# A change to a kernel

A Trainium2 kernel in raw Bass. Each change is traced through the code before it is run; then its result is given, and at the end why.

## The inputs

From the reference program:

~~~python
D_MODEL = 2048
BATCH = 1
SEQ = 256
DEPTH = 1
DEC_BATCH = 8
DEC_SEQ = 1
PAST_LEN = 1024
PAGE_SIZE = 128
N_HEADS = 8
HEAD_DIM = 64
V_DIM = 2 * HEAD_DIM
ATTN_QK = N_HEADS * 2 * HEAD_DIM
ATTN_WIDTH = N_HEADS * V_DIM
D_CONV = 1024
CONV_WIDTH = 3
D_FF = 5632
ROPE_THETA = 500000.0
ROT_DIM = HEAD_DIM // 4
Q_BLOCK = 128
LN_EPS = 1e-5
NEG_INF = -1e30
DEEPNORM_ALPHA = (2.0 * DEPTH) ** 0.25
DEEPNORM_BETA = (8.0 * DEPTH) ** -0.25
SPLIT_SIZES = (ATTN_QK, ATTN_QK, ATTN_WIDTH, D_CONV, D_CONV, D_CONV, D_MODEL, D_MODEL)
SPLIT_OFFSETS = [int(o) for o in np.cumsum(SPLIT_SIZES)[:-1]]
D_IN = int(sum(SPLIT_SIZES))
kernel_name = 'hybrid_diffattn_shortconv_macaron_deepnorm_step'
_drawn_inputs = setup_inputs
def setup_inputs(seed: int = 0) -> dict:
    key = jax.random.key(seed)
    ks = jax.random.split(key, 24)
    n_pages = PAST_LEN // PAGE_SIZE
    n_used = DEC_BATCH * n_pages
    n_pool = n_used + (n_used + 3) // 4
    def nrm(k, shape, scale):
        return jax.random.normal(k, shape, jnp.float32) * scale
    return {
        'x_prompt': nrm(ks[0], (BATCH, SEQ, D_MODEL), 1.0),
        'x_sample': nrm(ks[1], (DEC_BATCH, DEC_SEQ, D_MODEL), 1.0),
        'cache_k': nrm(ks[2], (DEPTH, n_pool, PAGE_SIZE, N_HEADS, V_DIM), 1.0),
        'cache_v': nrm(ks[3], (DEPTH, n_pool, PAGE_SIZE, N_HEADS, V_DIM), 1.0),
        'state_conv': nrm(ks[4], (DEPTH, DEC_BATCH, CONV_WIDTH - 1, D_CONV), 1.0),
        'page_table': jax.random.permutation(ks[5], n_pool)[:n_used].reshape(DEC_BATCH, n_pages).astype(jnp.int32),
        'ln_g': 1.0 + nrm(ks[6], (DEPTH, 3, D_MODEL), 0.02),
        'ln_b': nrm(ks[7], (DEPTH, 3, D_MODEL), 0.02),
        'ffn1_w_gate': nrm(ks[8], (DEPTH, D_MODEL, D_FF), D_MODEL ** -0.5),
        'ffn1_w_up': nrm(ks[9], (DEPTH, D_MODEL, D_FF), D_MODEL ** -0.5),
        'ffn1_w_down': nrm(ks[10], (DEPTH, D_FF, D_MODEL), D_FF ** -0.5 * DEEPNORM_BETA),
        'w_in': nrm(ks[11], (DEPTH, D_MODEL, D_IN), D_MODEL ** -0.5),
        'conv_w': nrm(ks[12], (DEPTH, CONV_WIDTH, D_CONV), CONV_WIDTH ** -0.5),
        'lambda_q1': nrm(ks[13], (DEPTH, HEAD_DIM), 0.1),
        'lambda_k1': nrm(ks[14], (DEPTH, HEAD_DIM), 0.1),
        'lambda_q2': nrm(ks[15], (DEPTH, HEAD_DIM), 0.1),
        'lambda_k2': nrm(ks[16], (DEPTH, HEAD_DIM), 0.1),
        'subln_g': 1.0 + nrm(ks[17], (DEPTH, V_DIM), 0.02),
        'w_attn_out': nrm(ks[18], (DEPTH, ATTN_WIDTH, D_MODEL), ATTN_WIDTH ** -0.5 * DEEPNORM_BETA),
        'w_conv_out': nrm(ks[19], (DEPTH, D_CONV, D_MODEL), D_CONV ** -0.5 * DEEPNORM_BETA),
        'w_o': nrm(ks[20], (DEPTH, D_MODEL, D_MODEL), D_MODEL ** -0.5 * DEEPNORM_BETA),
        'ffn2_w_gate': nrm(ks[21], (DEPTH, D_MODEL, D_FF), D_MODEL ** -0.5),
        'ffn2_w_up': nrm(ks[22], (DEPTH, D_MODEL, D_FF), D_MODEL ** -0.5),
        'ffn2_w_down': nrm(ks[23], (DEPTH, D_FF, D_MODEL), D_FF ** -0.5 * DEEPNORM_BETA),
    }
def setup_inputs(seed=0):
    import zlib
    import numpy as np
    out = dict(_drawn_inputs(seed))
    spreads = {}
    factors = {'lambda_q1': 7.841, 'lambda_k1': 8.0, 'lambda_q2': 7.725, 'lambda_k2': 8.0, 'subln_g': 8.0}
    for name, (base, spread) in spreads.items():
        noise = np.random.default_rng([zlib.crc32(name.encode()), seed]).standard_normal(out[name].shape)
        drawn = base * np.exp(spread * noise) if base else spread * noise
        out[name] = __import__('jax').numpy.asarray(drawn.astype(out[name].dtype))
    for name, factor in factors.items():
        out[name] = (out[name] * factor).astype(out[name].dtype)
    return out
~~~

## The kernel

This version passes the check below. Parts that the changes do not touch are left out, as marked.

~~~python
import itertools
from contextlib import ExitStack, contextmanager
import numpy as np
import concourse.bass as bass
from concourse import mybir
ALU = mybir.AluOpType
ACT = mybir.ActivationFunctionType
F32 = mybir.dt.float32
F32R = mybir.dt.float32r
I32 = mybir.dt.int32
AX = mybir.AxisListType.X
P = 128
D = 2048
T = 256
B = 8
N = T + B
F = 5632
HEADS, HD, VD = 8, 64, 128
DC = 1024
PAGE, PAGES = 128, 8
DT, FT, AT = D // P, F // P, DC // P
# ... lines 22 to 35 left out
ROWS = B * AT
# ... lines 37 to 40 left out
SLOTS = PAGES + 1
PT = 2
PAGE_SLOTS = 9
SEQS = 4
GROUPS = B // SEQS
# ... lines 46 to 68 left out
class Progress:
# ... lines 70 to 75 left out
    def steps(self, chunks):
        return ((self.split, 2 * chunks), *((slot, 16 * 2 * chunks // RING) for slot in self.landed),
# ... lines 78 to 82 left out
def program(nc, a, out):
    with ExitStack() as ctx:
        def sem(name):
            return ctx.enter_context(nc.semaphore(name))
# ... lines 87 to 96 left out
        TILE = N * 4
# ... lines 98 to 126 left out
        conv_state = at("conv_state", [P, AT, B, 2])
        rope_cs = at("rope_cs", [ROWS, 2, ROT])
        subln = at("subln", [P, 1])
        page_ids = at("page_ids", [1, 2, B * PAGES], I32)
# ... lines 131 to 167 left out
        scores = at("scores", [P, B, SLOTS, 2 * HEADS])
        s_sums = at("s_sums", [P, DC], F32, area)
        kv_at = (top + 31) // 32 * 32
        kv_ring = at("kv_ring", [P, PAGE_SLOTS, DC])
        m_hi = shifted("m_hi", [P, DT, N], F32R, kv_at)
        m_lo = shifted("m_lo", [P, DT, N], F32R, kv_at + DT * TILE)
        assert 2 * DT * TILE <= PAGE_SLOTS * DC * 4
# ... lines 175 to 177 left out
        z_k = shifted("z_k", [P, AT, N], F32, zk_at)
# ... lines 179 to 191 left out
        q_bcast = at("q_bcast", [P, SEQS, DC], F32, g_at + DT * TILE - SEQS * DC * 4)
# ... lines 193 to 211 left out
        conv_t = at("conv_t", [P, 3, AT, B], F32, ln_at)
        conv_new = at("conv_new", [P, AT, B, 2], F32, ln_at + 768)
        v_new = at("v_new", [P, HEADS, B], F32, ln_at + 1280)
        o_new = at("o_new", [P, HEADS, B], F32, ln_at + 1536)
# ... lines 216 to 221 left out
        o_sqs = at("o_sqs", [P, HEADS * B], F32, ln_at + 5696)
# ... lines 223 to 244 left out
        out_of = [sem("out_of_banks0"), sem("out_of_banks1")]
        x_hi_ready = sem("x_hi_ready")
        x_ready = sem("x_ready")
        h_hi_ready = sem("h_hi_ready")
        h_ready = sem("h_ready")
        dve_step = sem("dve_step")
        lam_prod_ready = sem("lam_prod_ready")
        lam_sum = sem("lam_sum")
        lam_exp = sem("lam_exp")
        ln_first = sem("ln_first")
        ln_first_sum = sem("ln_first_sum")
        ln_shifted = sem("ln_shifted")
        ln_squared = sem("ln_squared")
        ln_partial = sem("ln_partial")
        ln_sums = sem("ln_sums")
        ln_mean = sem("ln_mean")
        ln_mean_sq = sem("ln_mean_sq")
        ln_inverse = sem("ln_inverse")
        ln_spread = sem("ln_spread")
        ln_centred = sem("ln_centred")
        ln_var = sem("ln_var")
        ln_std = sem("ln_std")
        ln_scaled = sem("ln_scaled")
        ln_out = sem("ln_out")
        y_from_act = sem("y_from_act")
        y_from_dve = sem("y_from_dve")
        y_from_pool = sem("y_from_pool")
        ln_mean_copied = sem("ln_mean_copied")
        raw_hi_ready = sem("raw_hi_ready")
        raw_ready = sem("raw_ready")
        first_scaled = sem("first_scaled")
        first_out = sem("first_out")
        first_up = sem("first_up")
        cols_ready = sem("cols_ready")
        turned = sem("turned")
        tok_ready = sem("tok_ready")
        roped = sem("roped")
        s_roped = sem("s_roped")
        rot_in = sem("rot_in")
        rot_cs_in = sem("rot_cs_in")
        rot_back = sem("rot_back")
        new_scored = sem("new_scored")
        v_new_ready = sem("v_new_ready")
        q_stored = sem("q_stored")
# ... lines 289 to 294 stand in the diff
        sc_masked = sem("sc_masked")
        sc_max = sem("sc_max")
        sc_exp = sem("sc_exp")
        at_ready = sem("at_ready")
        at_turned = sem("at_turned")
        att_ready = sem("att_ready")
        pv_done = sem("pv_done")
        o_ready = sem("o_ready")
        o_std = sem("o_std")
        o_normed = sem("o_normed")
        o_turned = sem("o_turned")
        o_kept = sem("o_kept")
        conv_done = sem("conv_done")
        conv_new_ready = sem("conv_new_ready")
        conv_hi = sem("conv_hi")
        yc_ready = sem("yc_ready")
        ss_max1 = sem("ss_max1")
        ss_turned = sem("ss_turned")
        ss_diag = sem("ss_diag")
        ss_bcast = sem("ss_bcast")
        ss_shift = sem("ss_shift")
        ss_exp = sem("ss_exp")
        ss_sums = sem("ss_sums")
        ss_den = sem("ss_den")
        ss_attn = sem("ss_attn")
        ss_hi = sem("ss_hi")
        ss_split = sem("ss_split")
        new_bcast = sem("new_bcast")
        o_new_ready = sem("o_new_ready")
        sums_kept = sem("sums_kept")
        sums_ready = sem("sums_ready")
        by_head = sem("by_head")
        seqs_out = sem("seqs_out")
        os_square = sem("os_square")
        os_sumsq = sem("os_sumsq")
        os_std = sem("os_std")
        o_scaled = sem("o_scaled")
        o_hi_ready = sem("o_hi_ready")
        o_split = sem("o_split")
        m_sum = sem("m_sum")
        m_hi_ready = sem("m_hi_ready")
        m_ready = sem("m_ready")
        kv_stored = sem("kv_stored")
        k_sample_stored = sem("k_sample_stored")
        k_prompt_stored = sem("k_prompt_stored")
        conv_stored = sem("conv_stored")
        y_stored = sem("y_stored")
        q_scratch = nc.dram_tensor("q_scratch", [B, DC], F32, kind="Internal").ap()
        block = ctx.enter_context(nc.Block())
        K_CH, H_CH, A_CH = DT // KC, FT // KC, AT // KC
        FFN_PAIRS = F // WC
        OUT_PAIRS = D // WC // 2
        C_PAIRS = 3 * DC // (2 * WC)
        G_PAIRS = 2 * D // (2 * WC)
        CONSTS, MADE = 16 * 7, 13
        SHIFT_AFTER, SUMS_AFTER = 1, 1
        RAW_STEPS = DT + 2
        PAIRS_EARLY = PAIRS - 1
        PANELS = []
        for name, w, col, count, chunks in (
                ("k", "w_in", DC, 2, K_CH), ("v", "w_in", 2 * DC, 2, K_CH), ("c", "w_in", 3 * DC, 6, K_CH),
                ("conv_gate", "w_in", 6 * DC + D, 4, K_CH), ("conv_out", "w_conv_out", 0, 4, A_CH),
                ("attn_gate", "w_in", 6 * DC, 4, K_CH)):
            for i in range(count):
                PANELS.append((name, i, w, col + i * WC, chunks))
        MIDDLE = sum(chunks for *_, chunks in PANELS)
        CHUNKS_BEFORE = FFN_PAIRS * 2 * K_CH + 2 * OUT_PAIRS * H_CH + 2 * K_CH
        Q_TURN, K_TURN, V_TURN, LAMBDA_SUM = 2, 2 * K_CH, 4 * K_CH + 2, 2 * K_CH
        Q_ROPE, K_ROPE, ROT_BACK = 17, 26, 4 * 16
# ... lines 364 to 369 stand in the diff
        V_STEP = 72, 78, 88, 94, 100, 107, 113, 120, 123, 127, 131, 134, 137, 140, 144, 147
        SUMS_OUT = [V_STEP[PAGES * (g + 1) - 1] for g in range(GROUPS)]
        BY_HEAD = V_STEP[-1] + 3
        HEAD = 38, 50, 62, 78, 88, 122, 131, 140
        TURN, VALUES = 6, 8
        NORMED = (0, 1, 2), (3, 4), (5, 6, 7)
        NORM = [HEAD[heads[-1]] + VALUES + 5 for heads in NORMED]
        PAGE_ORDER = sorted([(K_MULT[j] - 3, "k", j) for j in range(PAGES_K)]
                            + [(V_STEP[v // SEQS] + 1 - (SEQS - 1 - v % SEQS), "v", v) for v in range(PAGES_K)])
        PAGE_INDEX = {(kind, n): i for i, (_, kind, n) in enumerate(PAGE_ORDER)}
        PAGE_LOAD = []
        for i, (need, kind, n) in enumerate(PAGE_ORDER):
            freed = -2 * K_CH
            if i >= PAGE_SLOTS:
                _, was, m = PAGE_ORDER[i - PAGE_SLOTS]
                freed = K_MULT[m] + 5 if was == "k" else V_STEP[m // SEQS] + 9
            PAGE_LOAD.append(max(freed, min(i - 8, need + 1) if i < PAGE_SLOTS else need + 1,
                                 PAGE_LOAD[-1] if PAGE_LOAD else -8))
            assert PAGE_LOAD[-1] <= need + 4, (i, need, kind, n, PAGE_LOAD[-1])
        CONV = 84
        def head_at(x, after):
            return [h for h in range(HEADS) if HEAD[h] + after == x]
        @block.sync
        def _(sp):
            n = Count()
            def chunk(w, k0, col):
                sp.wait_ge(w_lo_ready, n.add())
                s = (n.n - 1) % RING
                src = w[k0 * P:(k0 + KC) * P, bass.ds(col, WC)].rearrange("(k p) n -> p k n", p=P)
                sp.dma_start(w_raw[:, s], src).then_inc(w_landed[s], 16)
            def x_pair(i):
                two = slice(KC * i, KC * (i + 1))
                sp.dma_start(y_norm[:, two], a["x_t"][:, two]).then_inc(x_in[i], 16)
            def first_chunks(gate, up):
                n.add(2)
                for k in range(KC):
                    for s, w in enumerate((gate, up)):
                        sp.dma_start(w_raw[:, s, k], w[k * P:(k + 1) * P, 0:WC]
                                     ).then_inc(w_landed_first[s] if k == 0 else w_landed[s], 16)
            def ffn(gate, up, down, before=None):
                if before is not None:
                    first_chunks(gate, up)
                    for c in range(1, K_CH):
# ... lines 413 to 434 left out
            def page(cache, number, i):
                slot = i % PAGE_SLOTS
                sp.dma_start(kv_ring[:, slot], cache[0, bass.ds(number, 1)].rearrange("a k h e -> (a k) (h e)")
                             ).then_inc(kv_landed[slot], 16)
            numbers = {}
            def pages(x):
                for i, (_, kind, n_) in enumerate(PAGE_ORDER):
# ... lines 442 to 446 left out
                    order, at_once = (0, PAGES) if kind == "k" else (1, SEQS)
                    if n_ % at_once == 0:
                        numbers[kind] = page_numbers(order, n_, at_once)
                    if i >= PAGE_SLOTS:
                        _, was, m = PAGE_ORDER[i - PAGE_SLOTS]
# ... lines 452 to 485 left out
        def _(pool):
            nc.gpsimd.memset(ones[:], 1.0).then_inc(made, 1)
            nc.gpsimd.memset(ident[:], 0.0).then_inc(made, 1)
            nc.gpsimd.memset(mask[:], 0.0).then_inc(made, 1)
            nc.gpsimd.memset(eps[:, 0:1], LN_EPS / ALPHA ** 2).then_inc(made, 1)
            nc.gpsimd.memset(eps[:, 1:2], LN_EPS).then_inc(made, 1)
            nc.gpsimd.memset(pick[:], 0.0).then_inc(made, 1)
            pool.wait_ge(made, 6)
            nc.gpsimd.affine_select(out=ident[:], in_=ident[:], compare_op=ALU.not_equal, fill=1.0, base=0,
                                    pattern=[[-1, P]], channel_multiplier=1).then_inc(made, 1)
            for j in (0, 2):
                nc.gpsimd.affine_select(out=mask[:, j], in_=mask[:, j], compare_op=ALU.is_ge, fill=NEG, base=0,
                                        pattern=[[-1, P]], channel_multiplier=1).then_inc(made, 1)
            for g in range(GROUPS):
                for part in range(2):
                    if part == 1:
                        pool.wait_ge(made, 10 + 2 * g)
                    nc.gpsimd.affine_select(out=pick[:, g], in_=pick[:, g], compare_op=ALU.not_equal, fill=1.0,
                                            base=-(2 * g + part) * HEADS, pattern=[[-1, HEADS], [-P // SEQS, SEQS]],
                                            channel_multiplier=1).then_inc(made, 1)
            pool.dma_start(page_ids[:, 0], a["page_table"]).then_inc(page_ids_in, 16)
            pool.dma_start(page_ids[:, 1], a["page_table_by_step"]).then_inc(page_ids_in, 16)
            for dst, src in ((ln_g, "ln_g"), (ln_b, "ln_b"), (conv_w, "conv_w"), (conv_state, "state_conv"),
                             (rope_cs, "rope_sample"), (subln, "subln_g"), (lam_in, "lambdas")):
                pool.dma_start(dst[:], a[src]).then_inc(const_in, 16)
            pool.wait_ge(s_roped, 1)
            pool.dma_start(q_scratch.rearrange("b (t d) -> (b t) d", d=P), q_s[:]).then_inc(q_stored, 16)
            pool.wait_ge(q_stored, 16)
            def query(b):
                pool.dma_start(q_bcast[:, b % SEQS], q_scratch[b:b + 1].broadcast_to([P, DC])
                               ).then_inc(qb_landed[b % SEQS], 16)
            def gather_rotated(z):
                for half, c in itertools.product(range(2), range(2)):
                    first = c * HD + half * ROT
                    pool.dma_start(rot[c * HD:(c + 1) * HD, half], z[first:first + ROT, :, 0:T]).then_inc(rot_in, 16)
            def put_back(k, z):
                pool.wait_ge(roped, k)
                for half, c in itertools.product(range(2), range(2)):
                    first = c * HD + half * ROT
                    pool.dma_start(z[first:first + ROT, :, 0:T], rot[c * HD:(c + 1) * HD, half]).then_inc(rot_back, 16)
            for b in range(SEQS):
                query(b)
            pool.wait_ge(first_out, 2 * MC)
            pool.dma_start(rot_cs[:], a["rope_prompt"]).then_inc(rot_cs_in, 16)
            gather_rotated(z_q)
            put_back(1, z_q)
# ... lines 532 to 542 stand in the diff
                nc.gpsimd.tensor_tensor(two, two, mean[:].rearrange("p (a n) -> p a n", a=1).broadcast_to([P, KC, N]),
                                        ALU.subtract).then_inc(ln_centred, 1)
            pool.wait_ge(ln_scaled, (NORMS - 1) * DT + POOL_SHIFTS[-1] + 1)
            for t in POOL_SHIFTS:
                nc.gpsimd.tensor_scalar(y_norm[:, t], y_norm[:, t], ln_g[:, NORMS - 1, t:t + 1], ln_b[:, NORMS - 1, t:t + 1],
                                        ALU.mult, ALU.add).then_inc(y_from_pool, 1)
        @block.tensor
        def _(pe):
            n = Count()
            uses = [Count(), Count()]
            def products(banks, s, m, k, hi, lo, kt, last):
                acc = ps[:, 4 * banks + m, 0:N]
                wh, wl = w_hi[:, s, k, m * P:(m + 1) * P], w_lo[:, s, k, m * P:(m + 1) * P]
                nc.tensor.matmul(acc, wh, hi[:, kt], start=(kt == 0), stop=False)
                nc.tensor.matmul(acc, wh, lo[:, kt], start=False, stop=False)
                return nc.tensor.matmul(acc, wl, hi[:, kt], start=False, stop=last)
            def bank_free(banks, m, first_bank, last_bank):
                pe.wait_ge(out_of[banks], uses[banks].add())
                if first_bank is not None and m == 0:
                    pe.wait_ge(*first_bank)
                if last_bank is not None and m == MC - 1:
                    pe.wait_ge(*last_bank)
            def panel_chunk(banks, hi, lo, c, chunks, ready=None, first_bank=None, last_bank=None, by_tile=True):
                pe.wait_ge(w_lo_ready, n.add() + RING)
                s = (n.n - 1) % RING
                if c == 0 and ready is not None:
                    for k in range(KC):
                        pe.wait_ge(*ready(k))
                        for m in range(MC):
                            if k == 0:
                                bank_free(banks, m, first_bank, last_bank)
                            mm = products(banks, s, m, k, hi, lo, k, False)
                    mm.then_inc(w_used, 1)
                    return
                if ready is not None:
                    pe.wait_ge(*ready(KC * c + KC - 1))
                if c < chunks - 1 or not by_tile:
                    for k, m in itertools.product(range(KC), range(MC)):
                        if c == 0 and k == 0:
                            bank_free(banks, m, first_bank, last_bank)
                        last = c * KC + k == chunks * KC - 1
                        mm = products(banks, s, m, k, hi, lo, c * KC + k, last)
                        if last and m < MC - 1:
                            mm.then_inc(tile_done, 1)
# ... lines 587 to 733 left out
            def prompt_scores(h):
# ... lines 735 to 739 left out
                if h > NORMED[0][-1]:
                    pe.wait_ge(o_turned, sum(h > heads[-1] for heads in NORMED))
                    pe.wait_ge(o_new_ready, sum(x + new < HEAD[h] for x, new in zip(SOFTMAX, NEW_TOKEN)))
                for c in range(2):
                    q, k = z_q[c * HD:(c + 1) * HD, h], z_k[c * HD:(c + 1) * HD, h]
# ... lines 745 to 764 left out
            def page_values(step):
                g, j = divmod(step, PAGES)
                slots = []
                for k in range(SEQS):
                    i = PAGE_INDEX["v", SEQS * step + k]
                    slots.append(i % PAGE_SLOTS)
                    pe.wait_ge(kv_landed[i % PAGE_SLOTS], 16 * (i // PAGE_SLOTS + 1))
                for half in range(2):
                    for k in range(SEQS):
                        at_page = PAD * (1 - g) + (k * SLOTS + j) * 2 * HEADS
                        rows = slice(k * P // SEQS, (k + 1) * P // SEQS)
                        mm = nc.tensor.matmul(ps[rows, 6 + half], s_flat[:, at_page:at_page + P // SEQS].bitcast(F32),
                                              kv_ring[:, slots[k], half * WC:(half + 1) * WC],
                                              start=(j == 0), stop=(j == PAGES - 1), skip_group_check=True)
                mm.then_inc(v_free, 1)
            def middle(x):
# ... lines 781 to 806 left out
                for g in range(GROUPS):
                    turn, sums = SOFTMAX_BANKS[g]
                    if x == SOFTMAX[g] - 1:
# ... lines 810 to 812 left out
                        nc.tensor.transpose(ps[0:64, turn, 0:P], s_max[:], ident[:]).then_inc(ss_turned, 1)
                    if x == SOFTMAX[g] + 1:
                        pe.wait_ge(ss_diag, g + 1)
                        nc.tensor.matmul(ps[:, turn, 0:64], ones[0:64], s_diag[:], start=True, stop=True).then_inc(ss_bcast, 1)
# ... lines 817 to 819 left out
                    if x == SOFTMAX[g] + NEW_TOKEN[g]:
                        pe.wait_ge(ss_attn, g + 1)
                        nc.tensor.matmul(ps[:, sums, 0:SEQS * HEADS], ones[:], s_attn(g)[:, :, PAGES], start=True, stop=True
                                         ).then_inc(new_bcast, 1)
                for step in range(2 * PAGES):
                    if x == V_STEP[step]:
# ... lines 826 to 828 left out
                        if step == PAGES:
# ... lines 830 to 838 left out
                if x == BY_HEAD + 3:
                    pe.wait_ge(os_square, 1)
                    nc.tensor.matmul(ps[:, 7, 0:B * HEADS], ones[:], o_sqs[:], start=True, stop=True).then_inc(os_sumsq, 1)
# ... lines 842 to 854 left out
        def _(sc):
# ... lines 856 to 1020 left out
            tokens.n = 0
            for k in range(KC):
                sc.dma_start(y_norm[:, k], a["x_t"][:, k]).then_inc(x_in_first if k == 0 else x_in[0], 16)
            sc.wait_ge(made, 6)
            nc.scalar.activation(warm[:], eps[:, 1:2], ACT.Silu)
            first_chunks()
            hi_pair(0, 1)
            split_hi(LEAD - 2)
            ffn(0, norm=1)
            at_.skip_panel(1, K_CH)
            def prompt_exp(h):
                sc.wait_ge(sc_max, h + 1)
                for part in range(2):
                    for c in range(2):
                        blocks = prob[:, c, 0:1] if part == 0 else prob[:, c, 1:3]
                        i = 2 * part + c
                        nc.scalar.activation(blocks, blocks, ACT.Exp, bias=stats[:, h, 4 + i:5 + i],
                                             accum_out=stats[:, h, 8 + i:9 + i]).then_inc(sc_exp, 1)
            def attention_turned(h):
                sc.wait_ge(at_turned, h + 1)
                nc.scalar.activation(attn_t[:], ps[:, 4, 0:3 * P].rearrange("p (b q) -> p b q", b=3),
                                     ACT.Copy).then_inc(att_ready, 1)
            def prompt_out(h):
                i = next(i for i, heads in enumerate(NORMED) if h in heads)
                sc.wait_ge(pv_done, h + 1)
                if i > 0:
                    sc.wait_ge(o_kept, i)
                for part in range(2):
                    o = ps[:, 5, part * VD:(part + 1) * VD]
                    first = stats[:, h, 12 + 2 * part:13 + 2 * part]
                    nc.scalar.activation(o_tok[:, h - NORMED[i][0], part], o, ACT.Copy, scale=first)
                    nc.scalar.activation(o, o, ACT.Square, scale=first,
                                         accum_out=stats[:, h, 18 + part:19 + part]).then_inc(o_ready, 1)
            def out_of_panel(name, i):
                if name == "k":
                    take_out(0, K_CH, ACT.Copy, lambda m: z_k[:, MC * i + m])
                if name == "v":
                    take_out(0, K_CH, ACT.Copy, lambda m: z_v[:, MC * i + m])
                if name == "c":
                    if i == 0:
                        sc.wait_ge(new_scored, 1)
                    if i == 2:
                        sc.wait_ge(k_sample_stored, 16)
                        sc.wait_ge(rot_back, 2 * ROT_BACK)
                    take_out(0, K_CH, ACT.Copy, lambda m: z_all[:, MC * i + m])
                if name == "conv_gate":
                    sc.wait_ge(k_mult, PAGES * (SEQS + i + 1))
                    take_out(0, K_CH, ACT.Sigmoid, lambda m: sig_conv[:, MC * i + m])
                if name == "conv_out":
                    at_.skip_panel(0, A_CH)
                if name == "attn_gate":
                    take_out(0, K_CH, ACT.Sigmoid, lambda m: sig_attn[:, MC * i + m])
            def sample_columns(z):
                nc.scalar.activation(s_cols[:].rearrange("p (b t) -> p t b", t=AT), z[:, :, T:N], ACT.Copy).then_inc(cols_ready, 1)
            z_all = z_c[:].rearrange("p c t n -> p (c t) n")
            ends = list(itertools.accumulate(chunks for *_, chunks in PANELS))
            assert n.n == CHUNKS_BEFORE + LEAD, n.n - CHUNKS_BEFORE
            for x in range(LEAD, MIDDLE + LEAD):
                split_hi(1)
                if x == LEAD:
                    first_panel_out(1, ACT.Identity, z_q[:, MC:AT])
                    sc.wait_ge(first_out, 2 * MC)
                    sample_columns(z_q)
                for i in range(PAIRS_EARLY, PAIRS):
                    if x == LEAD + 1 + i - PAIRS_EARLY:
                        hi_pair(1, i)
                if x - LEAD + 1 in ends:
                    out_of_panel(*PANELS[ends.index(x - LEAD + 1)][:2])
                if x == K_TURN + LEAD - 1:
                    sc.wait_ge(tok_ready, 1)
                    sc.wait_ge(out_of[0], out_n[0]())
                    sample_columns(z_k)
                if x == Q_TURN + LEAD + 1:
                    sample_rows(q_s[:])
                if x == LAMBDA_SUM + LEAD + 1:
                    sc.wait_ge(lam_sum, 1)
                    nc.scalar.activation(lam[:, 0:2], ps[:, 7, 0:2], ACT.Exp).then_inc(lam_exp, 1)
                if x == K_TURN + LEAD + 1:
                    sample_rows(qk_s[:])
                if x == K_TURN + LEAD + 6:
                    sc.wait_ge(s_roped, 2)
                    sc.dma_start(out["k_sample"].rearrange("b (t d) -> (b t) d", d=P), qk_s[:]).then_inc(k_sample_stored, 16)
                if x == LATE_STORES:
                    sc.wait_ge(rot_back, 2 * ROT_BACK)
                    sc.dma_start(out["k_prompt_t"].rearrange("(t p) n -> p t n", p=P), z_k[:, :, 0:T]).then_inc(k_prompt_stored, 16)
                if x == LATE_STORES + 3:
                    sc.wait_ge(tok_ready, 4)
                    sc.dma_start(out["v_prompt"].rearrange("(j p) e -> p j e", p=P), v_tok[:]).then_inc(kv_stored, 16)
                if x == V_TURN + LEAD + 1:
                    tokens(v_tok[:, 0], 4)
                    tokens(v_tok[:, 1], 6)
                    nc.scalar.activation(v_new[:], z_v[:, :, T:N], ACT.Copy).then_inc(v_new_ready, 1)
                if x == V_TURN + LEAD + 2:
# ... lines 1114 to 1132 left out
                for g in range(GROUPS):
# ... lines 1134 to 1137 left out
                    if x == SOFTMAX[g] + 12:
                        sc.wait_ge(ss_attn, g + 1)
                        sc.wait_ge(flat_zeroed, 1)
                        if g == 1:
                            sc.wait_ge(v_free, PAGES)
# ... lines 1143 to 1152 left out
                if x == SUMS_OUT[0] + LEAD + 1:
                    sc.wait_ge(v_free, PAGES)
# ... lines 1155 to 1159 left out
                if x == BY_HEAD + 5:
                    sc.wait_ge(seqs_out, 1)
                    nc.scalar.activation(o_sqs[:].rearrange("p (h b) -> p h b", b=B), o_all[:, :, T:N], ACT.Square).then_inc(os_square, 1)
                if x == BY_HEAD + 7:
                    sc.wait_ge(os_sumsq, 1)
                    nc.scalar.activation(o_sqs[:], ps[:, 7, 0:B * HEADS], ACT.Sqrt,
# ... lines 1166 to 1186 left out
        def _(v):
# ... lines 1188 to 1334 left out
            def out_and_norm(k, chunks, factor):
# ... lines 1336 to 1410 left out
                for i in range(PAIRS):
                    two = slice(KC * i, KC * (i + 1))
                    if i in POOL_CENTRES:
                        v.wait_ge(ln_centred, POOL_CENTRES.index(i) + 1)
# ... lines 1415 to 1438 left out
                                h_hi[:, bass.ds(i * MC, MC)].bitcast(F32), ALU.subtract).then_inc(h_ready, 1)
            def ffn(k, norm):
                if k == 0:
                    split_with_x()
                    ffn_pair(0, 2 * K_CH - 1)
                    pairs_before = 1
                else:
                    up = first_gu[:, 1]
                    first_panel_out(1, up)
                    split_lo(1)
                    first_means(1, up, dve_step)
                    split_lo(1)
                    v.wait_ge(dve_step, own.add(MC))
                    v.wait_ge(first_out, 3 * MC)
                    for m in range(MC):
                        V.scalar_tensor_tensor(hid[:, m], up[:, m], first_wg[:, 1, m, 1:2], first_gu[:, 0, m], ALU.add,
                                               ALU.mult).then_inc(first_up, 1)
                    split_lo(1)
                    centre(PAIRS - 1)
                    scale_x(k, PAIRS - 1)
                    split_lo(1)
                    lo_pair(k, PAIRS - 1)
                    h_low(0)
                    split_lo(2 * K_CH - 1 - 3)
                    ffn_pair(1, K_CH)
                    pairs_before = 2
                if k == 0:
                    constants()
                with loop(v, FFN_PAIRS - pairs_before, *at_.steps(K_CH), (panels_h, 1)) as i:
                    split_lo(2 * K_CH - 1)
                    ffn_pair(i + pairs_before, K_CH)
                out_and_norm(norm, H_CH, 0.5 / ALPHA)
            def z_pair(page=None):
                split_lo(2 * K_CH, page)
                at_.skip_panel(0, K_CH)
                at_.skip_panel(1, K_CH)
            def page_products(j):
                slot = PAGE_INDEX["k", j] % PAGE_SLOTS
                b = j // PAGES
                if j % PAGES == 0:
                    v.wait_ge(qb_landed[b % SEQS], 16 * (b // SEQS + 1))
                v.wait_ge(kv_landed[slot], 16 * (PAGE_INDEX["k", j] // PAGE_SLOTS + 1))
                keys = kv_ring[:, slot]
# ... lines 1482 to 1488 stand in the diff
                x = rows.rearrange("p (g d) -> p g d", d=HD)
                x1, x2 = x[:, :, 0:ROT], x[:, :, ROT:2 * ROT]
                cos, sin = (rope_cs[:, f].rearrange("p (a r) -> p a r", a=1).broadcast_to([ROWS, 2, ROT]) for f in range(2))
                V.tensor_tensor(rope_t[:, 0], x1, cos, ALU.mult)
                V.tensor_tensor(rope_t[:, 1], x2, sin, ALU.mult)
                V.tensor_tensor(rope_t[:, 2], x2, cos, ALU.mult)
                then(V.tensor_tensor(rope_t[:, 3], x1, sin, ALU.mult))
                V.tensor_tensor(x1, rope_t[:, 0], rope_t[:, 1], ALU.subtract)
                V.tensor_tensor(x2, rope_t[:, 2], rope_t[:, 3], ALU.add).then_inc(s_roped, 1)
            def rope_prompt():
                for f in range(2):
                    ins = V.tensor_tensor(rot_t[:, f], rot[:], rot_cs[:, f].rearrange("p (a n) -> p a n", a=1)
                                          .broadcast_to([P, 2, T]), ALU.mult)
                then(ins)
                V.tensor_tensor(rot[:, 0], rot_t[:, 0, 0], rot_t[:, 1, 1], ALU.subtract)
                V.tensor_tensor(rot[:, 1], rot_t[:, 0, 1], rot_t[:, 1, 0], ALU.add).then_inc(roped, 1)
            v.sem_inc(w_lo_ready, RING)
            v.sem_inc(h_ready, 1)
            first_chunks()
            lo_pair(0, 1)
            split_lo(LEAD - 2)
            ffn(0, norm=1)
            first_panel_out(1, z_q[:, MC:AT])
            split_lo(1)
            first_means(1, z_q[:, MC:AT], first_scaled)
            def prompt_max(h):
                v.wait_ge(sc_done, h + 1)
                if h >= 1:
                    v.wait_ge(at_ready, h)
                then(V.scalar_tensor_tensor(prob[:].rearrange("p c b k -> p c (b k)"), ps[:, 4:6, 0:3 * P], SCALE,
                                            mask[:].rearrange("p (a b) k -> p a (b k)", a=1).broadcast_to([P, 2, 3 * P]),
                                            ALU.mult, ALU.add))
                v.sem_inc(sc_masked, 1)
                V.tensor_reduce(stats[:, h, 0:2], prob[:, :, 0], AX, ALU.max)
                then(V.tensor_reduce(stats[:, h, 2:4], prob[:, :, 1:3].rearrange("p c b k -> p c (b k)"), AX, ALU.max))
                V.tensor_scalar(stats[:, h, 4:8], stats[:, h, 0:4], -1.0, None, ALU.mult).then_inc(sc_max, 1)
            def prompt_attn(h):
                v.wait_ge(sc_exp, 4 * (h + 1))
                if h >= 1:
                    v.wait_ge(at_turned, h)
                sums = stats[:, h, 8:12].rearrange("p (i c) -> p i c", c=2)
                rec = stats[:, h, 12:16].rearrange("p (i c) -> p i c", c=2)
                then(V.reciprocal(stats[:, h, 12:16], stats[:, h, 8:12]))
# ... lines 1532 to 1547 left out
            def new_scores(part):
# ... lines 1549 to 1552 left out
                if part == 1:
                    V.tensor_scalar(neg_eye[:], ident[0:ROWS, 0:ROWS], -NEG, NEG, ALU.mult, ALU.add)
                    V.memset(scores[:, :, PAGES], NEG)
                    then(V.tensor_reduce(s_tmp[:], q_s[:].rearrange("p (g d) -> p g d", d=HD), AX, ALU.add))
                if part == 2:
                    each = [ROWS, B, AT, 2]
                    own_row = lambda m: m.rearrange("p (b t c) -> p b t c", b=B, c=1).broadcast_to(each)
                    new = scores[0:ROWS, :, PAGES].rearrange("p b (t c) -> p b t c", c=2)
# ... lines 1561 to 1563 left out
            def softmax(x, g):
                first = SOFTMAX[g]
                turn, sums = SOFTMAX_BANKS[g]
# ... lines 1567 to 1573 left out
                if x == first + 3:
                    v.wait_ge(ss_turned, g + 1)
                    then(V.tensor_reduce(s_col[:], ps[0:64, turn, 0:P], AX, ALU.max))
                    V.tensor_scalar(s_diag[:], ident[0:64, 0:64], s_col[:], None, ALU.mult).then_inc(ss_diag, 1)
                if x == first + 5:
                    v.wait_ge(ss_bcast, g + 1)
                    top_score = ps[:, turn, 0:64].rearrange("p (b a c) -> p b a c", b=SEQS, a=1)
# ... lines 1581 to 1605 left out
            def conv(x):
# ... lines 1607 to 1631 left out
                if x == CONV + 2:
                    V.tensor_copy(conv_new[:, :, :, 0], conv_state[:, :, :, 1]).then_inc(conv_new_ready, 1)
                    V.tensor_copy(conv_new[:, :, :, 1], u[:, :, T:N]).then_inc(conv_new_ready, 1)
                    for j in range(3):
                        ins = V.tensor_tensor(conv_t[:, j], taps[j],
                                              conv_w[:, j].rearrange("p (t a) -> p t a", a=1).broadcast_to([P, AT, B]), ALU.mult)
# ... lines 1638 to 1640 left out
                    then(V.tensor_tensor(conv_o[:, :, T:N], conv_t[:, 0], conv_t[:, 2], ALU.add))
            def out_of_panel(name, i):
                if name != "conv_out":
                    at_.skip_panel(0, K_CH)
                    return
                for m in range(MC):
                    wait_tile(m, A_CH)
                    g = sig_conv[:, MC * i + m]
                    V.tensor_tensor(g, g, ps[:, m, 0:N], ALU.mult).then_inc(out_of[0], 1)
                    out_n[0].add()
            ends = list(itertools.accumulate(chunks for *_, chunks in PANELS))
            assert n.n == CHUNKS_BEFORE + LEAD, n.n - CHUNKS_BEFORE
            for x in range(LEAD, MIDDLE + LEAD):
                split_lo(1)
                for i in range(PAIRS_EARLY, PAIRS):
                    if x == LEAD + 1 + i - PAIRS_EARLY:
                        lo_pair(1, i)
                    if x == LEAD + i - PAIRS_EARLY:
                        centre(i)
                        scale_x(1, i)
                if x - LEAD + 1 in ends:
                    out_of_panel(*PANELS[ends.index(x - LEAD + 1)][:2])
                if x == Q_TURN + 4:
                    v.wait_ge(tok_ready, 1)
                    rope_sample(q_s[:])
                if x == Q_ROPE:
                    v.wait_ge(rot_cs_in, 16)
                    v.wait_ge(rot_in, ROT_BACK)
                    rope_prompt()
                if x == LAMBDA_SUM + 5:
                    v.wait_ge(lam_exp, 1)
                    then(V.tensor_tensor(lam[:, 2:3], lam[:, 1:2], lam[:, 0:1], ALU.subtract))
                    then(V.tensor_scalar(lam[:, 2:3], lam[:, 2:3], -LAMBDA_INIT, None, ALU.add))
                if x == K_TURN + 5:
                    v.wait_ge(tok_ready, 2)
                    rope_sample(qk_s[:])
                if x == K_ROPE:
                    v.wait_ge(rot_in, 2 * ROT_BACK)
                    rope_prompt()
                for part in range(3):
                    if x == K_TURN + 15 + 3 * part:
                        new_scores(part)
                for j in range(PAGES_K):
# ... lines 1684 to 1690 stand in the diff
                    v.wait_ge(v_new_ready, 1)
                    V.memset(s_flat[:].bitcast(F32), 0.0).then_inc(flat_zeroed, 1)
                for h in head_at(x, 4):
                    prompt_max(h)
                for h in head_at(x, 7):
                    prompt_attn(h)
                for i in range(len(NORMED)):
                    if x == NORM[i] + 2:
                        head_norm(i)
                for g in range(GROUPS):
                    softmax(x, g)
                conv(x)
                if x == SUMS_OUT[1] + LEAD + 1:
                    v.wait_ge(v_free, 2 * PAGES)
                    v.wait_ge(sums_kept, 1)
                    V.scalar_tensor_tensor(s_sums[:], ps[:, 6:8].rearrange("p c n -> p (c n)"), group_rows[:, 1:2], s_sums[:],
                                           ALU.mult, ALU.add).then_inc(sums_ready, 1)
                if x == BY_HEAD + LEAD + 1:
                    v.wait_ge(by_head, 1)
                    v.wait_ge(o_new_ready, 2)
                    for half in range(2):
                        for four in range(2):
                            heads = slice(MC * four, MC * (four + 1))
                            sums = ps[:, 6 + four].rearrange("p (h k g x s) -> p x s h g k", h=MC, k=SEQS, g=GROUPS, x=2)[:, half, MC * four]
                            o = o_all[:, heads, T:N].rearrange("p h (g k) -> p h g k", k=SEQS)
                            also = o_new[:, heads].rearrange("p h (g k) -> p h g k", k=SEQS) if half == 0 else o
                            ins = V.tensor_tensor(o, sums, also, ALU.add)
                        if half == 0:
                            then(ins)
                    ins.then_inc(seqs_out, 1)
                if x == BY_HEAD + 8:
                    v.wait_ge(os_std, 1)
                    then(V.reciprocal(o_sqs[:], o_sqs[:]))
                    V.scalar_tensor_tensor(o_all[:, :, T:N], o_all[:, :, T:N], subln[:],
                                           o_sqs[:].rearrange("p (h b) -> p h b", b=B), ALU.mult, ALU.mult).then_inc(o_scaled, 1)
                t = (x - (MIDDLE + LEAD - A_CH)) * KC
                if t >= 0:
                    v.wait_ge(o_hi_ready, t // KC + 1)
                    V.tensor_tensor(o_lo[:, t:t + KC], o_all[:, t:t + KC], o_hi[:, t:t + KC].bitcast(F32),
                                    ALU.subtract).then_inc(o_split, 1)
            panels_m = Count()
            with loop(v, OUT_PAIRS, *at_.steps(A_CH), (panels_m, 2)) as i:
                for banks in range(2):
# ... lines 1734 to 1747 left out
def rope_tables():
    inv = np.power(np.float32(500000.0), -np.arange(0, 2 * ROT, 2, dtype=np.float32) / np.float32(2 * ROT))
    ang = (np.arange(PAGE * PAGES + 1, dtype=np.float32)[:, None] * inv.astype(np.float32)).astype(np.float32)
# ... lines 1751 to 1755 left out
_OUTS = {"y_t": (D, N), "k_prompt_t": (DC, T), "v_prompt": (T, DC), "k_sample": (B, DC), "v_sample_t": (DC, B),
         "conv_prompt_t": (DC, 2), "conv_sample_t": (DC, B, 2)}
def kernel(**inputs):
# ... lines 1759 to 1763 left out
    arrays |= {
        "x_t": np.concatenate([x["x_prompt"][0], x["x_sample"][:, 0]]).T.reshape(DT, P, N).transpose(1, 0, 2),
        "page_table": x["page_table"].reshape(1, -1),
        "page_table_by_step": x["page_table"].reshape(B // SEQS, SEQS, PAGES).transpose(0, 2, 1).reshape(1, -1),
        "ln_g": feats(x["ln_g"], DT), "ln_b": feats(x["ln_b"], DT), "conv_w": feats(x["conv_w"], AT),
        "state_conv": x["state_conv"][0].reshape(B, 2, AT, P).transpose(3, 2, 0, 1),
# ... lines 1770 to 1786 left out
    return (yt[:T].reshape(1, T, D), yt[T:].reshape(B, 1, D),
            r["k_prompt_t"].T.reshape(1, 1, T, *heads), r["v_prompt"].reshape(1, 1, T, *heads),
            r["conv_prompt_t"].T.reshape(1, 1, 2, DC),
            r["k_sample"].reshape(1, B, 1, *heads), r["v_sample_t"].T.reshape(1, B, 1, *heads),
            r["conv_sample_t"].transpose(1, 2, 0).reshape(1, B, 2, DC))
~~~

## The check

Each version is built for the chip and then run in the instruction-level simulator with its race detector on. The run must end, and the outputs must be finite and agree with the reference within bounds. A version can fail by a data race, a semaphore race, a deadlock, NaN or inf, wrong values, a read of memory that it has not written, or a refusal by the build. The simulator fills memory that was never written with NaN and refuses most reads of bytes that still belong to an earlier tile. The race detector takes semaphore waits and drains, with what follows from them, as order. Queue order serves between TensorE's matmuls and transposes, except in the row-tile case below; on another engine it does not order a compute instruction's write after an earlier compute instruction's read, whatever the distance. It also counts as data races, when nothing orders them, two engines on one PSUM bank and 32-partition quadrant, reads included; two matmuls from different row tiles of one tiling mode into one bank and quadrant; and two Pool instructions in which different Q7 cores both read or both write the same 16 partitions, the cores being counted from each operand's start partition. A wait on an engine's compute instruction covers its earlier compute instructions. Most reads of SBUF or PSUM bytes last written under another tensor's name are refused, padding included.

## Change 1, to the kernel above

~~~diff
--- before.py
+++ after.py
@@ -289,6 +289,7 @@
         qb_landed = [sem(f"qb_landed{i}") for i in range(SEQS)]
         kv_landed = [sem(f"kv_landed{i}") for i in range(PAGE_SLOTS)]
         k_mult = sem("k_mult")
+        k_mult_pool = sem("k_mult_pool")
         k_free = sem("k_free")
         v_free = sem("v_free")
         sc_done = sem("sc_done")
@@ -364,6 +365,8 @@
         LATE_STORES = 149
         PAGES_K, STEP_PAGES = B * PAGES, SEQS
         K_MULT = [9 + 3 * j // 2 if j < 50 else 84 + 19 * (j - 50) // 10 for j in range(PAGES_K)]
+        POOL_PAGES = tuple(range(14, 50, 4))
+        by_dve = lambda j: j + 1 - sum(m <= j for m in POOL_PAGES)
         SOFTMAX = [K_MULT[PAGES_K // 2 - 1] + 2, K_MULT[-1] + 2]
         SOFTMAX_BANKS = (7, 6), (4, 5)
         NEW_TOKEN = 12, 10
@@ -532,11 +535,22 @@
             pool.wait_ge(tok_ready, 2)
             pool.wait_ge(rot_back, ROT_BACK)
             gather_rotated(z_k)
-            for b in range(SEQS, B):
-                pool.wait_ge(k_mult, PAGES * (b - SEQS + 1))
-                query(b)
-                if b == SEQS:
-                    put_back(2, z_k)
+            for j in range(POOL_PAGES[-1] + 1):
+                if j in POOL_PAGES:
+                    slot, turn = PAGE_INDEX["k", j] % PAGE_SLOTS, PAGE_INDEX["k", j] // PAGE_SLOTS
+                    b = j // PAGES
+                    pool.wait_ge(qb_landed[b % SEQS], 16 * (b // SEQS + 1))
+                    pool.wait_ge(kv_landed[slot], 16 * (turn + 1))
+                    nc.gpsimd.tensor_tensor(kv_ring[:, slot], kv_ring[:, slot], q_bcast[:, b % SEQS], ALU.mult
+                                            ).then_inc(k_mult_pool, 1)
+                if (j + 1) % PAGES == 0 and j < PAGES * (B - SEQS):
+                    b = SEQS + j // PAGES
+                    pool.wait_ge(k_mult, by_dve(j))
+                    if j >= POOL_PAGES[0]:
+                        pool.wait_ge(k_mult_pool, j + 1 - by_dve(j))
+                    query(b)
+                    if b == SEQS:
+                        put_back(2, z_k)
             pool.wait_ge(ln_mean_copied, 1)
             for i in POOL_CENTRES:
                 two = y[:, KC * i:KC * (i + 1)]
@@ -1482,7 +1496,10 @@
                 V.tensor_tensor(keys, keys, q_bcast[:, b % SEQS], ALU.mult).then_inc(k_mult, 1)
             def page_scores(j):
                 keys = kv_ring[:, PAGE_INDEX["k", j] % PAGE_SLOTS]
-                v.wait_ge(k_mult, j + 1)
+                if j in POOL_PAGES:
+                    v.wait_ge(k_mult_pool, POOL_PAGES.index(j) + 1)
+                else:
+                    v.wait_ge(k_mult, by_dve(j))
                 V.tensor_reduce(scores[:, j // PAGES, j % PAGES], keys.rearrange("p (g d) -> p g d", d=HD),
                                 AX, ALU.add).then_inc(k_free, 1)
             def rope_sample(rows):
@@ -1684,7 +1701,7 @@
                     if x == K_MULT[j] + 1:
                         page_scores(j)
                 for j in range(PAGES_K):
-                    if x == K_MULT[j]:
+                    if x == K_MULT[j] and j not in POOL_PAGES:
                         page_products(j)
                 if x == V_TURN + 7:
                     v.wait_ge(tok_ready, 4)
~~~

### Trace

1. The diff, hunk by hunk.
 - Semaphores: adds `k_mult_pool`.
 - Constants: adds `POOL_PAGES = tuple(range(14, 50, 4))` and `by_dve(j)`.
 - Pool block: the four-trip query loop becomes a loop over `j` in 0..46. It multiplies some pages in `kv_ring` by `q_bcast`, increments `k_mult_pool`, and issues `query(4..7)` and `put_back(2, z_k)`. It touches `kv_landed`, `qb_landed` and `k_mult`.
 - `page_scores`: the wait becomes `k_mult_pool` for Pool pages and `by_dve(j)` on `k_mult` for the others.
 - DVE main loop: `page_products(j)` is skipped for pages in `POOL_PAGES`.

2. The constants. `range(14, 50, 4)` gives 14, 18, 22, 26, 30, 34, 38, 42, 46, which is nine pages. `by_dve(7)` = 8, `by_dve(15)` = 16 - 1 = 15, `by_dve(23)` = 24 - 3 = 21, `by_dve(31)` = 32 - 5 = 27, `by_dve(46)` = 47 - 9 = 38, `by_dve(48)` = 40, `by_dve(63)` = 64 - 9 = 55. The lambda counts the DVE products through page j, and it matches the skip in the DVE loop.

3. Legality of the Pool multiply. It is an fp32 `tensor_tensor` with both inputs and the output in SBUF over 128 partitions, and PSUM is not touched. Input and output both start at partition 0, so each Q7 core keeps to the same 16 partitions from page to page. The two-input contention with VectorE costs time only. This closes as legal.

4. Who writes the operands? `kv_ring[:, slot]` is filled by `page(...)`, which increments `kv_landed[slot]` by 16. Pool waits for `16 * (turn + 1)`, the same threshold the DVE form uses. For page 14, b = 1 and `pool.wait_ge(qb_landed[1], 16)` is met by the initial `query(1)`. For page 34, b = 4 and the wait is `qb_landed[0]` at 32, which `query(4)` meets. That query was issued at j = 7, earlier in this same loop. For page 46, b = 5 and the wait is `qb_landed[1]` at 32, from `query(5)` issued at j = 15. Every source is written under its own name and waited for.

5. Can a query overwrite `q_bcast` while a product still reads it? `query(4)` at j = 7 waits `k_mult` at 8, and pages 0..7 are all DVE pages. `query(5)` at j = 15 waits `k_mult` at 15 and `k_mult_pool` at 16 - 15 = 1, which covers page 14. `query(6)` at j = 23 waits 21 and 3, covering 14, 18 and 22. `query(7)` at j = 31 waits 27 and 5. All readers of each slot are covered, so there is no race here.

6. Does `page_scores` read after the product? For page 14 it waits `k_mult_pool` at index 0 + 1 = 1. For page 46 it waits for 9, which is the total. For page 15 it waits `k_mult` at 15, the count after the DVE product of page 15. The reduce then increments `k_free`, still once per page for 64 in all, so the ring release keeps its numbering. The SP wait between `_, was, m = PAGE_ORDER[i - PAGE_SLOTS]` and line 485 is left out, but `k_free` is still incremented in page order by one engine.

7. Does Pool block DVE in a ring of waits early on? At j = 7 Pool waits `k_mult` at 8: `K_MULT[7]` = 9 + 10 = 19. It then runs `put_back(2, z_k)`, which waits `roped` at 2, given by DVE at `K_ROPE` = 26. Before x = 26 the last DVE product is page 11, at x = 25. The first DVE wait on a Pool product is `page_scores(14)` at x = `K_MULT[14] + 1` = 31. DVE therefore reaches `rope_prompt()` before it needs a Pool product. At j = 15 Pool waits for the page 15 product at x = 31, where `K_MULT[15]` = 9 + 22 = 31. In that trip page_scores(14) runs first, needing only the earlier Pool multiply. No cycle appears here.

8. Who else waits on `k_mult`, whose total has changed? Its printed increment is `V.tensor_tensor(keys, keys, q_bcast[:, b % SEQS], ALU.mult).then_inc(k_mult, 1)` in `page_products`. It ran 64 times before and now runs 64 - 9 = 55 times. The ACT block has, unchanged, in `out_of_panel`:
 `if name == "conv_gate": sc.wait_ge(k_mult, PAGES * (SEQS + i + 1))`.
 `PANELS` lists `("conv_gate", "w_in", 6 * DC + D, 4, K_CH)`, so i is 0, 1, 2, 3 and the thresholds are 8·5 = 40, 8·6 = 48, 8·7 = 56 and 8·8 = 64. The old total of 64 satisfied the last one exactly.

9. First trips of that wait. For i = 0, 40 is reached by the product of page 48, since `by_dve(48)` = 40. Is Pool's read of `q_bcast` slot 0 for pages 34 and 38 ordered before ACT writes `sig_conv`? The latest is page 38. Its score is at x = `K_MULT[38] + 1` = 67, after a wait on `k_mult_pool`, and page 48 is at x = 9 + 72 = 81 on DVE. The ACT wait covers DVE's earlier instructions, and those follow Pool's product. For i = 1, 48 is reached by page 56 (57 - 9), at x = 84 + 11 = 95. Page 46 was scored at x = 79. Neither of these is a race.

10. For i = 2 the threshold is 56, while the semaphore stops at 55 after page 63, at x = `K_MULT[63]` = 84 + 24 = 108. Could `k_mult_pool` help? It is a different semaphore, and its nine increments do not reach `k_mult`. Could a left-out line raise `k_mult`? The old thresholds of 64 pages fit one increment per page, and no hunk adds another. The ACT sequencer stops at the third `conv_gate` panel, and the fourth threshold of 64 is also out of reach.

11. Consequence. ACT is in program order, so its `split_hi(1)` for later chunks, its `take_out` for the panel and all its later softmax and output work never run. `panel_chunk` on TensorE waits `w_lo_ready`, which follows the split of weights, and waits `out_of[banks]` before bank reuse. DVE later waits `sc_exp` and `os_std`, which ACT supplies. These waits can never complete, whatever the schedule.

12. Remaining place: the Pool tail, `pool.wait_ge(ln_mean_copied, 1)` and the centring, comes after the new loop, which ends at page 46. `POOL_PAGES[-1] + 1` = 47 trips include j = 31, so all four queries are issued. Nothing fails there first.

13. Weighing. The new Pool reads and writes are ordered by `kv_landed`, `qb_landed`, `k_mult_pool` and the two query waits. The certain fault is the untouched ACT wait at 56, then 64, on a semaphore that now ends at 55. No printed race comes before it, since the 40 and 48 thresholds still order Pool's reads through DVE. The forecast is that the run stops with ACT waiting for ever.

Verdict before the run: it deadlocks (chance of passing: 2 in 100).

### Result

The version deadlocked.

~~~text
DeadlockException: Deadlock detected!
simulate(): machine quiescent with 49 timeline(s) still parked — deadlock:
  core 0 I-10178: parked on SemWait { wait: SyncWait { sync_type: semaphore, id: 127, ant_name: Some("out_of_banks0"), wait_mode: sem_ge_imm, wait_value: Some(109), wait_reg: None }, receive_overhead_ns: 29 }
  core 0 
~~~

## Trying a fix

Steps 8 and 10 found it: ACT's `conv_gate` waits ask `k_mult` for 56 and 64, beyond its 55. The printed timeline, parked on `out_of_banks0` at 109, is likely a TensorE bank wait downstream; the other 48 are cut. Repaired waits must also cover `k_mult_pool`, because `sig_conv` likely overlays `q_bcast`.

~~~diff
--- before.py
+++ after.py
@@ -1079,5 +1079,7 @@
                     take_out(0, K_CH, ACT.Copy, lambda m: z_all[:, MC * i + m])
                 if name == "conv_gate":
-                    sc.wait_ge(k_mult, PAGES * (SEQS + i + 1))
+                    j = PAGES * (SEQS + i + 1) - 1
+                    sc.wait_ge(k_mult, by_dve(j))
+                    sc.wait_ge(k_mult_pool, j + 1 - by_dve(j))
                     take_out(0, K_CH, ACT.Sigmoid, lambda m: sig_conv[:, MC * i + m])
                 if name == "conv_out":
~~~

The pairs become 33 and 7, 39 and 9, 47 and 9, 55 and 9, all within the totals of 55 and 9. Each pair covers every product through page 39, 47, 55 or 63, so both readers of the query slots are ordered before `sig_conv` is written. Pool's products do not need these panels to be taken out. The remaining risk is a left-out wait on `k_mult` or a race that the stop hid; no printed line shows either. Chance of passing: 87 in 100.

The patched version passed the check.

The run confirms that the deadlock is gone and no race shows; the patched version was not run on a chip. The patch cures the fault and keeps all nine Pool pages. "Repaired waits must also cover `k_mult_pool`" is false: `page_scores(38)` and `page_scores(46)` wait for Pool before DVE issues products 39 and 47, so the lowered `k_mult` waits already order Pool's work. The second wait adds no order and gives up no overlap. That `sig_conv` overlays `q_bcast` rests on left-out lines.

## Why change 1 failed

The rule comes from the code: a wait above a semaphore's final count never ends. Before the change, all 64 page products incremented `k_mult`, so the last `conv_gate` threshold was exactly its total.

A chip would be harmed too. The debugging-hangs page of the Trainium skill lists unsatisfiable semaphore waits as a cause of hangs (not run on a chip).

The trace in hindsight. Steps 8 and 10 decided it, and they hold. Step 9 takes `sig_conv` to share bytes with `q_bcast`; the line that places `sig_conv` is left out. Step 10 infers from the old thresholds that no left-out line raises `k_mult`. The deadlock, and the pass of the patched version, which changed nothing but the `conv_gate` waits, agree with that inference. The pass also bears out step 7, which finds no cycle of waits between Pool and DVE.

To carry over. When some increments of a semaphore move to another engine and semaphore, recount every remaining wait on the old one, on every engine, against its new final count, and check that the lowered wait still orders the moved work.
